# A change to a kernel

A Trainium2 kernel in raw Bass. Each change is traced through the code before it is run; then its result is given, and at the end why.

## The inputs

From the reference program:

~~~python
D_MODEL = 1024
BATCH = 1
SEQ = 256
DEPTH = 2
MEM_LEN = 256
HEAD_DIM = 64
N_SELF_HEADS = 12
N_KV_HEADS_SWA = 3
N_CROSS_HEADS = 4
SWA_WINDOW = 128
BLOCK = 128
ROPE_THETA = 10000.0
D_FF = 3584
N_EXPERTS = 8
TOP_K = 2
RMS_EPS = 1e-6
N_MIXERS = 2
MAX_START = 4096
SELF_W = N_SELF_HEADS * HEAD_DIM
KV_W_SWA = N_KV_HEADS_SWA * HEAD_DIM
CROSS_W = N_CROSS_HEADS * HEAD_DIM
IN_W_SWA = SELF_W + 2 * KV_W_SWA + CROSS_W
IN_W_SB = 3 * SELF_W + CROSS_W
MIX_W = SELF_W + CROSS_W
kernel_name = "hybrid_swa_stickbreak_memx_moe"
_drawn_inputs = setup_inputs
def setup_inputs(seed: int = 0) -> dict:
    key = jax.random.key(seed)
    ks = jax.random.split(key, 32)
    f32 = jnp.float32
    def nrm(k, shape, fan_in):
        return jax.random.normal(k, shape, f32) * (fan_in ** -0.5)
    def gain(k):
        return 1.0 + 0.05 * jax.random.normal(k, (D_MODEL,), f32)
    x = jax.random.normal(ks[0], (BATCH, SEQ, D_MODEL), f32)
    mem = jax.random.normal(ks[1], (BATCH, MEM_LEN, D_MODEL), f32)
    start = jax.random.randint(ks[2], (BATCH, 1), 0, MAX_START, dtype=jnp.int32)
    positions = start + jnp.arange(SEQ, dtype=jnp.int32)[None, :]
    return {
        "x": x,
        "mem": mem,
        "positions": positions,
        "l0_attn_pre_g": gain(ks[3]),
        "l0_mem_g": gain(ks[4]),
        "l0_w_in": nrm(ks[5], (D_MODEL, IN_W_SWA), D_MODEL),
        "l0_w_mem_kv": nrm(ks[6], (D_MODEL, 2 * CROSS_W), D_MODEL),
        "l0_sinks": 0.5 * jax.random.normal(ks[7], (N_SELF_HEADS,), f32),
        "l0_w_out": nrm(ks[8], (MIX_W, D_MODEL), MIX_W),
        "l0_attn_post_g": gain(ks[9]),
        "l0_ffn_pre_g": gain(ks[10]),
        "l0_w_gate": nrm(ks[11], (D_MODEL, D_FF), D_MODEL),
        "l0_w_up": nrm(ks[12], (D_MODEL, D_FF), D_MODEL),
        "l0_w_down": nrm(ks[13], (D_FF, D_MODEL), D_FF),
        "l0_ffn_post_g": gain(ks[14]),
        "l1_attn_pre_g": gain(ks[15]),
        "l1_mem_g": gain(ks[16]),
        "l1_w_in": nrm(ks[17], (D_MODEL, IN_W_SB), D_MODEL),
        "l1_w_mem_kv": nrm(ks[18], (D_MODEL, 2 * CROSS_W), D_MODEL),
        "l1_w_out": nrm(ks[19], (MIX_W, D_MODEL), MIX_W),
        "l1_attn_post_g": gain(ks[20]),
        "l1_ffn_pre_g": gain(ks[21]),
        "l1_w_router": nrm(ks[22], (D_MODEL, N_EXPERTS), D_MODEL),
        "l1_w_gate": nrm(ks[23], (N_EXPERTS, D_MODEL, D_FF), D_MODEL),
        "l1_w_up": nrm(ks[24], (N_EXPERTS, D_MODEL, D_FF), D_MODEL),
        "l1_w_down": nrm(ks[25], (N_EXPERTS, D_FF, D_MODEL), D_FF),
        "l1_ffn_post_g": gain(ks[26]),
    }
def setup_inputs(seed=0):
    import zlib
    import numpy as np
    out = dict(_drawn_inputs(seed))
    spreads = {}
    factors = {'l1_mem_g': 8.0}
    for name, (base, spread) in spreads.items():
        noise = np.random.default_rng([zlib.crc32(name.encode()), seed]).standard_normal(out[name].shape)
        drawn = base * np.exp(spread * noise) if base else spread * noise
        out[name] = __import__('jax').numpy.asarray(drawn.astype(out[name].dtype))
    for name, factor in factors.items():
        out[name] = (out[name] * factor).astype(out[name].dtype)
    return out
~~~

## The kernel

This version passes the check below. Parts that the changes do not touch are left out, as marked.

~~~python
from contextlib import ExitStack
import concourse.bass as bass
from concourse import mybir
P = 128
D = 1024
KD = D // P
S = 256
NT = S // P
HD = 64
NH = 12
NKV = 3
NC = 4
# ... lines 13 to 16 left out
NB = FF // FB
CB = FB // P
NE = 8
CAP = P
MAX_JOBS = NE + NE // 2 - 1
NJ = MAX_JOBS + 1
SLOTS = 2 * S
# ... lines 24 to 27 left out
PW = KD * FB // 2
RAW = 6
CUT = 3
NPC = 6 * NB
# ... lines 32 to 54 left out
NORMS = ["l0_mem_g", "l0_attn_pre_g", "l0_attn_post_g", "l0_ffn_pre_g", "l1_mem_g", "l0_ffn_post_g",
         "l1_attn_pre_g", "l1_attn_post_g", "l1_ffn_pre_g", "l1_ffn_post_g"]
MEM0, PRE0, POST0, FPRE0, MEM1, FPOST0, PRE1, POST1, FPRE1, FPOST1 = range(len(NORMS))
NORM_ORDER = [(MEM0, 0), (MEM0, 1), (PRE0, 0), (PRE0, 1), (POST0, 0), (FPRE0, 0), (POST0, 1), (FPRE0, 1),
              (MEM1, 0), (MEM1, 1), (FPOST0, 0), (PRE1, 0), (FPOST0, 1), (PRE1, 1),
              (POST1, 0), (POST1, 1), (FPRE1, 0), (FPRE1, 1), (FPOST1, 0), (FPOST1, 1)]
NORM_COUNT = {x: n + 1 for n, x in enumerate(NORM_ORDER)}
NG = 2
PAIRS = (4, 5, 0, 1, 2, 3)
# ... lines 64 to 69 stand in the diff
    def __init__(self, filled, drained):
        self.filled, self.drained = filled, drained
        self.count = [0] * len(filled)
        self.at = {}
    def fill(self, label, bank, j=0):
        n = self.count[bank]
# ... lines 76 to 78 left out
    def full(self, label, j=0):
        bank, n = self.at[label]
        return self.filled[bank], n + j * TURN[bank]
    def empty(self, label, j=0):
        bank, n = self.at[label]
        return self.drained[bank], n + j * TURN[bank]
    def full_sem(self, label):
        return self.filled[self.at[label][0]]
    def empty_sem(self, label):
        return self.drained[self.at[label][0]]
def trunk(nc, t):
    with ExitStack() as ctx:
        def sb(name, shape, dt=F32):
            return ctx.enter_context(nc.sbuf_tensor(name, shape, dt))
        def sem(name):
            return ctx.enter_context(nc.semaphore(name))
        raw = sb("raw", [P, RAW, PW])
        w_hi = sb("w_hi", [P, CUT, PW], F32R)
        w_lo = sb("w_lo", [P, CUT, PW], F32R)
        x_hi = sb("x_hi", [P, KD, S], F32R)
        x_lo = sb("x_lo", [P, KD, S], F32R)
        h_hi = sb("h_hi", [P, 2, FB], F32R)
        h_lo = sb("h_lo", [P, 2, FB], F32R)
        hres = sb("hres", [P, NT, D])
# ... lines 103 to 107 left out
        gains = sb("gains", [P, NG, D])
        work = sb("work", [P, 5632])
        ident = sb("ident", [P, P])
# ... lines 111 to 118 left out
        before = work[:, P:2 * P]
# ... lines 120 to 131 left out
        rstd = sb("rstd", [P, len(NORMS), NT])
# ... lines 133 to 159 left out
        job_f = sb("job_f", [P, 4])
        job_i = sb("job_i", [P, 4], I32)
        entry = sb("entry", [P, NT, 2, 4], I32)
        blank = sb("blank", [P, NJ, 4], I32)
        table_in = blank
        goal_of = sb("goal_of", [P, NJ], I32)
        token_of = nmax[:, 0:3, :].rearrange("p a b -> p (a b)").bitcast(I32)
        gate_of = recip[:, 0:3, :].rearrange("p a b -> p (a b)")
        idle = sb("idle", [P, 2])
        take_i = sb("take_i", [P, 1], I32)
        give_i = sb("give_i", [P, 1], I32)
        psum = ctx.enter_context(nc.psum_tensor("psum", [P, 8, 512], F32))
        memT = reg_a[:, :].rearrange("p (k s) -> p k s", k=KD)
        xT = reg_b[:, :].rearrange("p (k s) -> p k s", k=KD)
        probs = reg_a[:, :].rearrange("p (u b h k) -> p u b h k", u=2, b=2, h=2)
        probsT0 = reg_b[:, :].rearrange("p (u b h k q) -> p u b h k q", u=2, b=2, h=2, k=2)
        probsT1 = xn[:, :, :].rearrange("p u (b h k q) -> p u b h k q", b=2, h=2, k=2)
        rope_q = xn[:, 0, :].rearrange("p (u c) -> p u c", u=2)
# ... lines 178 to 181 left out
        qT = work[:, 0:1536].rearrange("p (c s) -> p c s", c=6)
        kT = work[:, 1536:3072].rearrange("p (c s) -> p c s", c=6)
        v = work[:, 3072:4608].rearrange("p (t c) -> p t c", t=NT)
        kmT = work[:, 4608:5120].rearrange("p (c s) -> p c s", c=2)
        vm = work[:, 5120:5632].rearrange("p (t c) -> p t c", t=NT)
        qcT = mixT[:, 6:8, :]
        kdup = mixT[:, 0:3, :].rearrange("p k s -> p (k s)").rearrange("p (t g u c) -> p t g u c", t=NT, g=NKV, u=2)
        act0 = work[:, 0:1024].rearrange("p (t c) -> p t c", t=2)
        hid0 = work[:, 1024:3072].rearrange("p (u t c) -> p u t c", u=2, t=NT)
        act1 = act0
        hid1 = work[:, 1024:2048].rearrange("p (u c) -> p u c", u=2)
# ... lines 193 to 199 stand in the diff
        part0, part1 = xn, memb
        spare = reg_a[:, :].rearrange("p (t d) -> p t d", t=NT)
        xs = nc.dram_tensor("xs", (S, D), F32, kind="Internal").ap()
        ys = nc.dram_tensor("ys", (SLOTS + P, D), F32, kind="Internal").ap()
        table = nc.dram_tensor("table", (NJ * P, 4), I32, kind="Internal").ap()
        def unit(u, layer, i, tt):
# ... lines 206 to 212 left out
        def bank(b, lo=0, hi=512):
            return psum[:, b, lo:hi]
        filled = [sem(f"bank{b}_filled") for b in range(8)]
        drained = [sem(f"bank{b}_drained") for b in range(8)]
        raw_full = [sem(f"raw{s}_full") for s in range(RAW)]
        hi_ok = sem("hi_ok")
        lo_ok = sem("lo_ok")
        used = sem("used")
        part_hi = sem("part_hi")
        x_in, mem_in = [[sem(f"{name}{tt}_in") for tt in range(NT)] for name in ("x", "mem")]
        small_in = sem("small_in")
        first_x_gain_in = sem("first_x_gain_in")
        gain_in = [sem(f"gain{i}_in") for i in range(NG)]
        consts, ident_ok = sem("consts"), sem("ident_ok")
        summed, rstd_ok, scaled, added = sem("summed"), sem("rstd_ok"), sem("scaled"), sem("added")
        act_chain, dve_chain, pool_chain = sem("act_chain"), sem("dve_chain"), sem("pool_chain")
        angles, sines = sem("angles"), sem("sines")
        roped = sem("roped")
        max_ok, norm_ok = sem("max_ok"), sem("norm_ok")
        soft_a, soft_b, stick_a, stick_b = sem("soft_a"), sem("soft_b"), sem("stick_a"), sem("stick_b")
        silu_ok = sem("silu_ok")
        gap_ok, gexp_ok, chosen_ok, tables_ok = sem("gap_ok"), sem("gexp_ok"), sem("chosen_ok"), sem("tables_ok")
        pick_ok = sem("pick_ok")
        silu1_ok = sem("silu1_ok")
        stored = sem("stored")
        rows_out, blank_ok, entries_ok = sem("rows_out"), sem("blank_ok"), sem("entries_ok")
        moved, table_back, table_ok = sem("moved"), sem("table_back"), sem("table_ok")
# ... lines 240 to 246 stand in the diff
            w = w.rearrange("(k p) n -> p k n", p=P)
            return [w[:, 4 * half:4 * half + 4, lo:hi] for half in range(2)]
        def down_rows(w, b):
            w = w[b * FB:(b + 1) * FB, :].rearrange("(p c) n -> p c n", c=CB)
            return [w[:, 2 * half:2 * half + 2, :] for half in range(2)]
        pieces = []
# ... lines 253 to 255 left out
        place = {x: n for n, x in enumerate(pieces)}
        assert len(pieces) == NPC
# ... lines 258 to 262 left out
        for lo, hi in IN0:
            loads += cols(t["l0_w_in"], lo, hi)
        for lo in (0, 512):
            loads += cols(t["l0_w_out"], lo, lo + 512)
# ... lines 267 to 285 left out
        job_free = {}
# ... lines 287 to 291 left out
        def cut0_parts(i):
            lo, hi = CUT0_COLS[i]
            return [x[:, CUT0_SLOT[i], lo:hi] for x in (w_hi, w_lo)]
        def cut0_raw(i):
            lo, hi = CUT0_COLS[i]
# ... lines 297 to 313 left out
        def _(pe):
# ... lines 315 to 334 left out
            def turn(norm, tag, banks, tiles=range(NT), src=xn):
                for tt in tiles:
                    pe.wait_ge(scaled, NORM_COUNT[norm, tt])
# ... lines 338 to 345 left out
            def turned(tag, tt=None):
                for u in range(NT):
                    if tt in (None, u):
                        for hf in range(2):
                            pe.wait_ge(*bk.empty((tag, u, hf)))
            def memory_kv(layer, srcT, banks):
# ... lines 352 to 354 left out
                for half in range(2):
# ... lines 356 to 365 left out
                    for tt in range(NT):
                        for k in ks:
                            ins = pe.matmul(bank(banks[1], tt * 256, (tt + 1) * 256),
                                            srcT[:, k, tt * P:(tt + 1) * P], w.at(k, 256, 512),
                                            start=(tt == 0 and k == 0), stop=(k == KD - 1),
                                            skip_group_check=True)
# ... lines 372 to 380 left out
            def in_block(tag, banks, i, half):
# ... lines 382 to 393 left out
                if half == 0:
                    ins.then_inc(used, 1)
# ... lines 396 to 425 left out
            def scores(u, layer, i, tt, q, k, keys):
                lo, hi = keys
# ... lines 428 to 453 left out
            def weigh(u, i, nk, val, kt0, bb=None):
                bb = 6 + u % 2 if bb is None else bb
                begin(("o", u), bb)
                for b in range(2):
                    pe.wait_ge(*bk.empty(("pT", u, b)))
# ... lines 459 to 500 left out
            for label in (("qT", "a", 0), ("qT", "a", 1), ("kT", 0), ("kT", 1), ("in", "k", 0), ("in", "k", 1)):
                pe.wait_ge(*bk.empty(label))
            def unit_scores(unit):
                u, layer, i, tt, q, k, keys, val, kt0 = unit
                if (i, tt) == (1, 0):
                    for x in range(NT):
                        pe.wait_ge(*bk.empty(("qT", "b", x)))
                if (i, tt) == (NKV, 0):
                    for label in (("qcT", 0), ("kmT", 0), ("vm", 0)):
                        pe.wait_ge(*bk.empty(label))
# ... lines 511 to 528 left out
            for i in range(NKV):
                pe.wait_ge(*bk.empty(("o", UNITS0[NT * i][0])))
# ... lines 531 to 533 left out
            for i in range(NKV):
                pe.wait_ge(*bk.empty(("o", UNITS0[NT * i + 1][0])))
            mix_part(0, 1, {0: w[0]}, head_k, 2)
            weigh_unit(UNITS0[-1])
            pe.wait_ge(*bk.empty(("o", UNITS0[-2][0])))
            mix_part(0, 0, w, memory_k, 0)
            pe.wait_ge(*bk.empty(("o", UNITS0[-1][0])))
# ... lines 541 to 544 left out
            def gate_up(kind, b, tt, halves=range(2)):
# ... lines 546 to 549 left out
                for half in halves:
# ... lines 551 to 557 left out
                    if half == 0 and tt == NT - 1:
                        ins.then_inc(used, 1)
# ... lines 560 to 565 left out
            def turn_hidden(b, tt):
                pe.wait_ge(*bk.empty(("u0", b, tt)))
# ... lines 568 to 572 left out
            def down(b, tt):
# ... lines 574 to 576 left out
                pe.wait_ge(*bk.empty(("h0T", b, tt)))
                for half in range(2):
# ... lines 579 to 589 left out
                    if tt == NT - 1:
                        if b == NB - 1 and half == 1:
                            cut_free[m] = bk.full(("y0", tt, 1))
                        else:
                            ins.then_inc(used, 1)
# ... lines 595 to 670 left out
            def stick_scores(p):
                for b in range(2):
# ... lines 673 to 675 left out
                    pe.matmul(bank(bb, 0, 256), kT[r, p, 0:P], qT[r, p, :], start=True, stop=False,
                              skip_group_check=True)
# ... lines 678 to 703 left out
            def drained_all(*labels):
                for label in labels:
                    pe.wait_ge(*bk.empty(label))
# ... lines 707 to 765 left out
            ins.then_inc(used, 1)
# ... lines 767 to 773 left out
            ins.then_inc(used, 1)
# ... lines 775 to 830 left out
            n_jobs = pe.value_load(job_i[0:1, 3:4], min_val=NE, max_val=MAX_JOBS)
            for hf in range(2):
                pe.wait_ge(*bk.empty(("pre-gather", hf)))
            def expert_job(j, last):
                def jbegin(label, b):
                    pe.wait_ge(*bk.fill(label, b, j))
                def jcut(m, kind):
                    pe.wait_ge(lo_ok, NPC * j + (BASE + m + 1))
                    return cut_at(m, kind)
                def use(ins, m):
                    ins.then_inc(used, 1)
# ... lines 842 to 858 left out
                def expert_turn(b):
                    jbegin(("T", b), 7)
                    pe.wait_ge(*bk.empty(("u", b), j))
# ... lines 862 to 865 left out
                def expert_down(b, half):
# ... lines 867 to 869 left out
                    if half == 0:
                        pe.wait_ge(*bk.empty(("T", b), j))
# ... lines 872 to 885 left out
                def next_rows():
                    pe.wait_ge(rows_in, 16 * j + 16)
                    for hf in range(2):
                        jbegin(("gather", hf), 4 + hf)
                        for c in range(4):
                            k = 4 * hf + c
                            ins = pe.transpose(bank(4 + hf, c * P, (c + 1) * P), x_rows[:, k * P:(k + 1) * P],
                                               ident[:, :])
                        end(ins, ("gather", hf))
                for b in range(NB):
                    expert_rows("g", b)
                    if last and b == 0:
                        pe.wait_ge(pick_last_ok, 1)
                        begin(("pickT",), 6)
                        for tt in range(NT):
                            ins = pe.transpose(bank(6, tt * P, (tt + 1) * P), pick_last[:, tt, :], ident[:, :])
                        end(ins, ("pickT",))
# ... lines 903 to 905 left out
                    if b >= 1:
                        expert_down(b - 1, 0)
                        if b == NB - 1:
                            expert_turn(b)
                            if not last:
                                next_rows()
                        expert_down(b - 1, 1)
                expert_down(NB - 1, 0)
                expert_down(NB - 1, 1)
                if not last:
                    for hf in range(2):
# ... lines 917 to 929 stand in the diff
            assert tuple(bk.count[b] - base[b] for b in range(8)) == TURN
            assert n_used[0] - used_before == USED_TURN
            bk.count = list(base)
            n_used[0] = used_before
            expert_job(n_jobs - 1, True)
        @block.scalar
        def _(act):
# ... lines 937 to 941 left out
            def copy(label, out, src, scale=None):
                act.wait_ge(*bk.full(label))
                act.activation(out, src, ACT.Copy, scale=1.0 if scale is None else scale)\
                    .then_inc(bk.empty_sem(label), 1)
            def square_sum(norm, tt, out, src):
                act.activation(out, src, ACT.Square, accum_out=ssq[:, norm, tt:tt + 1]).then_inc(summed, 1)
# ... lines 948 to 952 left out
            def exps(u, i, layer, nk):
                K = nk * P
                if u >= 2 and u != UNITS1[0][0] and u != UNITS1[1][0]:
                    for b in range(2):
                        act.wait_ge(*bk.full(("pT", u - 2, b)))
# ... lines 958 to 960 left out
                for b in range(2):
# ... lines 962 to 966 left out
                    ins.then_inc(bk.empty_sem(("s", u, b)), 1)
# ... lines 968 to 992 left out
            def raise_part(label, out, src, j=0):
                act.wait_ge(*bk.full(label, j))
                act.activation(out, src, ACT.Copy).then_inc(part_hi, 1)
            def cut_high(m, n, round_no, free):
# ... lines 997 to 999 left out
                act.activation(w_hi[:, m % CUT, :], raw[:, n % RAW, :], ACT.Copy).then_inc(hi_ok, 1)
# ... lines 1001 to 1003 left out
            def cut_high_in(i):
                n = 2 + i
                act.wait_ge(raw_full[n % RAW], 16 * (n // RAW + 1))
                if i >= CUT:
                    act.wait_ge(*cut0_free[(0, 1, 2, 3, 3)[i - CUT]])
                act.activation(cut0_parts(i)[0], cut0_raw(i), ACT.Copy).then_inc(hi_ok, 1)
# ... lines 1010 to 1018 left out
            for tt in range(NT):
                act.wait_ge(x_in[tt], 16)
                act.wait_ge(*bk.full(("mem0T", tt, 1)))
# ... lines 1022 to 1050 left out
            def post_norm(norm, tt, labels, out):
                for hf in range(2):
                    act.wait_ge(*bk.full(labels + (tt, hf)))
                at = bk.at[labels + (tt, 0)][0]
                square_sum(norm, tt, out[:, tt, :], psum[:, at:at + 2, :].rearrange("p a b -> p (a b)"))
            def pre_norm(norm, tt, n_added):
                act.wait_ge(added, n_added + tt + 1)
# ... lines 1058 to 1065 left out
            for tt in range(NT):
                act.wait_ge(*bk.full(("f0T", tt, 1)))
                square_sum(MEM1, tt, xn[:, tt, :], memb[:, tt, :])
            for i, (kind, b, half) in enumerate(pieces):
                tt = half
                if kind == "g":
                    label = ("g0", b, tt)
                    act.wait_ge(*bk.full(label))
                    if b >= 1:
                        act.wait_ge(*bk.empty(("u0", b - 1, tt)))
                    act.activation(act0[:, tt, :], bank(bk.at[label][0]), ACT.Silu)\
                        .then_inc(bk.empty_sem(label), 1)
# ... lines 1078 to 1085 left out
            def cut_high1st(i):
                n = cut1_load(i)
                act.wait_ge(raw_full[n % RAW], 16 * (n // RAW + 1))
                act.wait_ge(*(cut_free[NPC - CUT + i] if i < CUT else cut1_free[CUT1_AFTER[i]]))
                act.activation(cut1_parts(i)[0], raw[:, n % RAW, cut1_cols(i)], ACT.Copy).then_inc(hi_ok, 1)
# ... lines 1091 to 1103 left out
            def log_terms(*pairs):
                for p in pairs:
                    for b in range(2):
                        act.wait_ge(*bk.full(("z", p, b)))
                    if p in PAIR_BEFORE:
                        act.wait_ge(*bk.full(("zc", PAIR_BEFORE[p], 1)))
# ... lines 1110 to 1115 left out
            def stick_exp(p):
                for b in range(2):
                    act.wait_ge(*bk.full(("zc", p, b)))
                if p in PAIR_BEFORE:
                    act.wait_ge(*bk.full(("os", PAIR_BEFORE[p])))
                for b in range(2):
                    ins = act.activation(stick[:, p % 2, b, :], bank(2 * (p % 2) + b, 0, 384), ACT.Exp)
                    ins.then_inc(bk.empty_sem(("zc", p, b)), 1)
# ... lines 1124 to 1167 left out
            def cut_high1(j, m):
# ... lines 1169 to 1171 left out
                else:
                    last = job_free[i]
# ... lines 1174 to 1176 left out
            post_norm(POST1, 0, ("mix", 1), spare)
            post_norm(POST1, 1, ("mix", 1), spare)
# ... lines 1179 to 1182 left out
            for m in range(1, CUT):
# ... lines 1184 to 1192 left out
            n_jobs = act.value_load(job_i[0:1, 3:4], min_val=NE, max_val=MAX_JOBS)
            def expert_job(j, last):
                def full(label):
                    act.wait_ge(*bk.full(label, j))
                for i, (kind, b, half) in enumerate(pieces):
                    if (kind, half) == ("g", 1):
                        full(("g", b))
                        act.activation(act1[:, b % 2, :], bank(bk.at["g", b][0]), ACT.Silu)\
                            .then_inc(bk.empty_sem(("g", b)), 1)
                        if b >= 1:
                            raise_part(("T", b - 1), h_hi[:, (b - 1) % 2, :], bank(7), j)
# ... lines 1204 to 1214 stand in the diff
                        act.activation(y_sb[:, 0:512], bank(0), ACT.Copy, scale=gate_of[:, bass.ds(j, 1)])\
                            .then_inc(bk.empty_sem(("y", 0)), 1)
                    if not last or i + CUT < NPC:
                        cut_high1(j, i + CUT)
            with act.Fori(0, n_jobs - 1) as j:
# ... lines 1220 to 1227 stand in the diff
            def link(ins):
                links[0] += 1
                ins.then_inc(dve_chain, 1)
                dve.wait_ge(dve_chain, links[0])
            def copy(label, out, src, scale=None):
                dve.wait_ge(*bk.full(label))
                ins = dve.tensor_copy(out, src) if scale is None else \
                    dve.tensor_scalar(out, src, scale, None, ALU.mult)
                ins.then_inc(bk.empty_sem(label), 1)
            def inverse_rms(norm, tt):
                dve.wait_ge(rstd_ok, NORM_COUNT[norm, tt])
            def gain_here(norm, tt):
                if tt == 0 and norm == PRE0:
                    dve.wait_ge(first_x_gain_in, 16)
                elif tt == 0:
                    dve.wait_ge(gain_in[norm % NG], 16 * (norm // NG + (norm % NG != PRE0)))
            def scale_rows(norm, tt, out, src):
                gain_here(norm, tt)
                inverse_rms(norm, tt)
                ins = dve.scalar_tensor_tensor(out=out, in0=src, scalar=rstd[:, norm, tt:tt + 1],
                                               in1=gains[:, norm % NG, :], op0=ALU.mult, op1=ALU.mult)
                ins.then_inc(scaled, 1)
                dve.wait_ge(scaled, NORM_COUNT[norm, tt])
# ... lines 1251 to 1255 left out
            def add_normed(norm, tt, out, src):
                dve.tensor_tensor(out[:, tt, :], src, gains[:, norm % NG, :], ALU.mult).then_inc(scaled, 1)
                dve.wait_ge(scaled, NORM_COUNT[norm, tt])
                inverse_rms(norm, tt)
                dve.scalar_tensor_tensor(out=hres[:, tt, :], in0=out[:, tt, :], scalar=rstd[:, norm, tt:tt + 1],
                                         in1=hres[:, tt, :], op0=ALU.mult, op1=ALU.add).then_inc(added, 1)
            def post_norm(norm, tt, labels, out):
                at = bk.at[labels + (tt, 0)][0]
                gain_here(norm, tt)
                dve.wait_ge(summed, NORM_COUNT[norm, tt])
                add_normed(norm, tt, out, psum[:, at:at + 2, :].rearrange("p a b -> p (a b)"))
                for hf in range(2):
                    dve.sem_inc(bk.empty_sem(labels + (tt, hf)), 1)
            def pre_norm(norm, tt, src):
                scale_rows(norm, tt, xn[:, tt, :], src[:, tt, :])
            def row_max(u, layer, i, tt, nk):
                K = nk * P
                for b in range(2):
                    dve.wait_ge(*bk.full(("s", u, b)))
# ... lines 1275 to 1281 left out
                else:
                    dve.tensor_scalar(nmax[:, u, :], nmax[:, u, :], -SCALE, None, ALU.mult).then_inc(max_ok, 1)
            def normalise(u, layer, i, nk):
                for b in range(2):
                    dve.wait_ge(*bk.empty(("s", u, b)))
# ... lines 1287 to 1311 left out
            def lower_part(label, out, src, high, j=None):
                n_part[0] += 1
                dve.wait_ge(part_hi, n_part[0] if j is None else n_part[0] + 9 * j)
                dve.tensor_tensor(out, src, high.bitcast(F32), ALU.subtract).then_inc(bk.empty_sem(label), 1)
            def cut_rest(m, n, count):
                dve.wait_ge(hi_ok, count)
                dve.tensor_tensor(w_lo[:, m % CUT, :], raw[:, n % RAW, :],
                                  w_hi[:, m % CUT, :].bitcast(F32), ALU.subtract).then_inc(lo_ok, 1)
            def lower_turned(tag, tt):
                for hf in range(2):
                    label = (tag, tt, hf)
                    part = (slice(None), slice(4 * hf, 4 * hf + 4), slice(tt * P, (tt + 1) * P))
                    lower_part(label, x_lo[part], bank(bk.at[label][0]).rearrange("p (c s) -> p c s", c=4),
                               x_hi[part])
            def cut_rest_in(i):
                dve.wait_ge(hi_ok, i + 1)
                hi, lo = cut0_parts(i)
                dve.tensor_tensor(lo, cut0_raw(i), hi.bitcast(F32), ALU.subtract).then_inc(lo_ok, 1)
# ... lines 1330 to 1363 left out
            for n, (tag, tt) in enumerate(ROPE):
# ... lines 1365 to 1370 left out
                dve.wait_ge(*bk.full(label))
# ... lines 1372 to 1378 left out
                ins.then_inc(bk.empty_sem(label), 1)
                dve.wait_ge(*bk.empty(label))
                if tag == "b":
                    dve.wait_ge(*bk.full(("qT", "a", tt)))
# ... lines 1383 to 1408 left out
            for i, (kind, b, half) in enumerate(pieces):
# ... lines 1410 to 1415 left out
                if kind == "u":
                    label = ("u0", b, tt)
                    dve.wait_ge(*bk.empty(("g0", b, tt)))
                    dve.wait_ge(*bk.full(label))
                    dve.tensor_tensor(hid0[:, b % 2, tt, :].rearrange("p (c q) -> p q c", c=CB),
                                      act0[:, tt, :].rearrange("p (q c) -> p q c", c=CB),
                                      bank(bk.at[label][0]).rearrange("p (q c) -> p q c", c=CB),
                                      ALU.mult).then_inc(bk.empty_sem(label), 1)
# ... lines 1424 to 1426 left out
            def cut_rest1st(i):
                n = cut1_load(i)
                dve.wait_ge(hi_ok, BASE1 + i + 1)
                hi, lo = cut1_parts(i)
                dve.tensor_tensor(lo, raw[:, n % RAW, cut1_cols(i)], hi.bitcast(F32), ALU.subtract).then_inc(lo_ok, 1)
# ... lines 1432 to 1442 left out
            def softplus(p):
                x = soft[:, p % 2, :, :]
                dve.wait_ge(soft_a, PAIR_COUNT[p])
                for b in range(2):
                    dve.scalar_tensor_tensor(out=x[:, b, :], in0=bank(2 * (p % 2) + b, 0, 384), scalar=0.0,
                                             in1=x[:, b, :], op0=ALU.max, op1=ALU.add)\
                        .then_inc(bk.empty_sem(("z", p, b)), 1)
                for b in range(2):
                    dve.wait_ge(*bk.empty(("z", p, b)))
# ... lines 1452 to 1457 left out
            def stick_clear(p):
                for b in range(2):
                    dve.wait_ge(*bk.empty(("zc", p, b)))
                clear(stick[:, p % 2, :, :]).then_inc(stick_b, 1)
            def mix_low(u, tt):
                part = [x[:, 1, :].rearrange("p (c s) -> p c s", c=2)[:, :, tt * P:(tt + 1) * P]
# ... lines 1464 to 1466 left out
            def stick_low(p):
                hi, lo = mix1(p, slice(0, S))
# ... lines 1469 to 1519 left out
            dve.wait_ge(*bk.full(("logits",)))
            dve.tensor_copy(logits[:, :, :], bank(0, 0, NT * NE).rearrange("p (t e) -> p t e", t=NT))\
                .then_inc(bk.empty_sem(("logits",)), 1)
            dve.wait_ge(*bk.empty(("logits",)))
# ... lines 1524 to 1540 left out
            dve.wait_ge(*bk.full(("rank",)))
            dve.tensor_copy(over[:, 0, :], bank(5, 2 * NE, 3 * NE))
            dve.scalar_tensor_tensor(out=rank[:, :, :], in0=bank(5, 0, NT * NE).rearrange("p (t e) -> p t e", t=NT),
                                     scalar=1.0, in1=chosen[:, :, :], op0=ALU.add, op1=ALU.mult)\
                .then_inc(bk.empty_sem(("rank",)), 1)
            dve.wait_ge(*bk.empty(("rank",)))
# ... lines 1547 to 1563 left out
            def gathered(label, hf, j=None):
                part = (slice(None), slice(4 * hf, 4 * hf + 4), slice(None))
# ... lines 1566 to 1593 left out
            link(dve.tensor_scalar(last_f[:, :], job_f[:, 3:4], -1.0, -float(CAP), ALU.add, ALU.mult))
            link(dve.tensor_scalar(row_f[:, :, :], row_f[:, :, :], last_f[:, 0:1], None, ALU.add))
# ... lines 1596 to 1598 left out
            for tt in range(NT):
                ins = dve.scalar_tensor_tensor(out=pick_last[:, tt, :], in0=iota_s[:, :], scalar=row_f[:, tt, 1:2],
                                               in1=pick_last[:, tt, :], op0=ALU.is_equal, op1=ALU.add)
            ins.then_inc(pick_last_ok, 1)
            dve.wait_ge(tables_ok, 1)
            n_jobs = dve.value_load(job_i[0:1, 3:4], min_val=NE, max_val=MAX_JOBS)
            parts_before = n_part[0]
            def expert_job(j, last):
                def full(label):
                    dve.wait_ge(*bk.full(label, j))
                for i, (kind, b, half) in enumerate(pieces):
                    if (kind, half) == ("g", 1) and b >= 1:
                        lower_part(("T", b - 1), h_lo[:, (b - 1) % 2, :], bank(7), h_hi[:, (b - 1) % 2, :], j)
                    if (kind, half) == ("u", 1):
                        dve.wait_ge(*bk.empty(("g", b), j))
                        full(("u", b))
                        dve.tensor_tensor(hid1[:, b % 2, :].rearrange("p (c q) -> p q c", c=CB),
                                          act1[:, b % 2, :].rearrange("p (q c) -> p q c", c=CB),
                                          bank(bk.at["u", b][0]).rearrange("p (q c) -> p q c", c=CB),
                                          ALU.mult).then_inc(bk.empty_sem(("u", b)), 1)
                    if (kind, b, half) == ("d", NB - 2, 0):
                        lower_part(("T", NB - 1), h_lo[:, (NB - 1) % 2, :], bank(7), h_hi[:, (NB - 1) % 2, :], j)
# ... lines 1621 to 1632 stand in the diff
                        dve.tensor_scalar(y_sb[:, 512:1024], bank(1), gate_of[:, bass.ds(j, 1)], None, ALU.mult)\
                            .then_inc(bk.empty_sem(("y", 1)), 1)
                    if not last or i + CUT < NPC:
                        cut_rest(i + CUT, i + CUT, NPC * j + (BASE + i + CUT + 1))
            with dve.Fori(0, n_jobs - 1) as j:
# ... lines 1638 to 1654 stand in the diff
            def link(ins):
                links[0] += 1
                ins.then_inc(pool_chain, 1)
                pool.wait_ge(pool_chain, links[0])
            def load_gain(n):
                g = t[NORMS[n]].rearrange("(a d) -> a d", a=1).to_broadcast((P, D))
                pool.dma_start(gains[:, n % NG, :], g).then_inc(gain_in[n % NG], 16)
            load_gain(MEM0)
            def where(m, lo, cmp, fill, step, ch):
                x = m[:, lo:lo + P]
                return pool.affine_select(out=x, in_=x, compare_op=cmp, fill=fill, base=0, pattern=[[step, P]],
                                          channel_multiplier=ch)
            def inverse_rms(norm, tt):
                x = rstd[:, norm, tt:tt + 1]
                pool.wait_ge(summed, NORM_COUNT[norm, tt])
                link(pool.tensor_scalar(x, ssq[:, norm, tt:tt + 1], 1.0 / D, EPS, ALU.mult, ALU.add))
                pool.tensor_tensor(x, x, mhalf[:, 0:1], ALU.pow).then_inc(rstd_ok, 1)
            pool.memset(mhalf[:, :], -0.5)
            link(pool.memset(ident[:, :], 0.0))
            where(ident, 0, ALU.not_equal, 1.0, -1, 1).then_inc(ident_ok, 1)
            for tt in range(NT):
                inverse_rms(MEM0, tt)
# ... lines 1677 to 1702 left out
            def expert_rows():
                pool.wait_ge(blank_ok, 16)
                pool.wait_ge(entries_ok, 1)
                for tt in range(NT):
                    for c in range(2):
                        pool.indirect_dma_start(
                            out=table, out_offset=bass.IndirectOffsetOnAxis(ap=row_i[:, tt, c:c + 1], axis=0),
# ... lines 1710 to 1715 left out
                link(pool.tensor_copy(gate_of[:, :].unsqueeze(2), table_in[:, :, 2:3].bitcast(F32)))
                pool.sem_inc(table_ok, 1)
                pool.wait_ge(rows_out, 16 * NT)
                pool.wait_ge(tables_ok, 1)
                n_jobs = pool.value_load(job_i[0:1, 3:4], min_val=NE, max_val=MAX_JOBS)
                pool.wait_ge(cleared, 16 * (SLOTS // P))
                with pool.Fori(0, n_jobs - 1) as j:
                    pool.wait_ge(*bk.full(("gather", 1), j - 1))
                    pool.tensor_copy(take_i[:, :], token_of[:, bass.ds(j + 1, 1)]).then_inc(index_ok, 1)
                    pool.wait_ge(index_ok, 2 * j + 1)
                    pool.tensor_tensor(idle[:, 0:1], mhalf[:, :], mhalf[:, :], ALU.add)
                    pool.indirect_dma_start(
                        out=x_rows, out_offset=None, in_=xs,
                        in_offset=bass.IndirectOffsetOnAxis(ap=take_i[:, 0:1], axis=0)).then_inc(rows_in, 16)
                    pool.wait_ge(moved, 16 * j + TABLED)
                    pool.tensor_copy(give_i[:, :], goal_of[:, bass.ds(j, 1)]).then_inc(index_ok, 1)
                    pool.wait_ge(index_ok, 2 * j + 2)
                    for hf in range(2):
                        pool.wait_ge(*bk.empty(("y", hf), j))
                    pool.tensor_tensor(idle[:, 1:2], mhalf[:, :], mhalf[:, :], ALU.add)
# ... lines 1736 to 1741 stand in the diff
                if tt == NT - 1 and norm + NG < len(NORMS) and norm != POST1:
                    pool.wait_ge(scaled, NORM_COUNT[norm, tt])
                    load_gain(norm + NG)
                if (norm, tt) == (FPRE1, NT - 1):
                    for u in range(NT):
                        pool.wait_ge(scaled, NORM_COUNT[norm, u])
                        pool.dma_start(xs[u * P:(u + 1) * P, :], xn[:, u, :]).then_inc(rows_out, 16)
                    load_gain(POST1 + NG)
                    expert_rows()
        @block.sync
        def _(sp):
            for tt in range(NT):
                sp.dma_start(memb[:, tt, :], t["mem"][0, tt * P:(tt + 1) * P, :]).then_inc(mem_in[tt], 16)
            def load(n, src):
                _, c, w = src.shape
                sp.dma_start(raw_at(n, c, w), src).then_inc(raw_full[n % RAW], 16)
            def clear_rows():
                sp.wait_ge(zeros_ok, 1)
                for q in range(SLOTS // P):
                    sp.dma_start(ys[q * P:(q + 1) * P, :], zeros).then_inc(cleared, 16)
            for m in range(NPC):
# ... lines 1763 to 1769 left out
            for tt in range(NT):
                sp.dma_start(hres[:, tt, :], t["x"][0, tt * P:(tt + 1) * P, :]).then_inc(x_in[tt], 16)
# ... lines 1772 to 1775 left out
            with nc.allow_non_contiguous_dma(reason="256 positions and 12 sinks"):
                sp.dma_start(pos_i[:, :], t["positions"].rearrange("a (t p) -> p (a t)", p=P)).then_inc(small_in, 16)
                sp.dma_start(sinks[:, :], t["l0_sinks"].rearrange("(a h) -> a h", a=1).to_broadcast((P, NH)))\
                    .then_inc(small_in, 16)
                sp.dma_start(wr[:, :, :], t["l1_w_router"].rearrange("(k p) e -> p k e", p=P)).then_inc(small_in, 16)
            clear_rows()
            for n, src in enumerate(loads[RAW:], RAW):
                sp.wait_ge(*free_after[n - RAW])
                load(n, src)
            def expert_load(e, m, free):
                kind, b, half = pieces[m]
                sp.wait_ge(*free)
                if (kind, b, half) == ("d", 0, 0):
                    sp.sem_inc(sp_step, 1)
                if kind == "d":
                    w = t["l1_w_down"][bass.ds(e, 1), b * FB:(b + 1) * FB, :]
                    src = w.rearrange("e (p c) n -> p (e c) n", c=CB)[:, 2 * half:2 * half + 2, :]
                else:
                    w = t["l1_w_gate" if kind == "g" else "l1_w_up"]
                    src = w[bass.ds(e, 1), 4 * half * P:4 * (half + 1) * P, b * FB:(b + 1) * FB]\
                        .rearrange("e (k p) n -> p (e k) n", p=P)
                load(m, src)
            def cut_of(j, m):
                return lo_ok, NPC * j + (BASE + m - RAW + 1)
            for m in range(RAW):
                expert_load(0, m, free_after[PRE + m - RAW])
            with sp.Fori(0, NE - 1) as j:
                for m in range(RAW, NPC):
                    expert_load(j, m, cut_of(j, m))
                for m in range(RAW):
                    expert_load(j + 1, m, cut_of(j, NPC + m))
            for m in range(RAW, NPC):
                expert_load(NE - 1, m, cut_of(NE - 1, m))
            sp.wait_ge(tables_ok, 1)
            n_jobs = sp.value_load(job_i[0:1, 3:4], min_val=NE, max_val=MAX_JOBS)
            with sp.If(n_jobs > NE):
                with sp.Fori(NE, n_jobs) as j:
                    e = sp.value_load(job_i[0:1, bass.ds(j - NE, 1)], min_val=0, max_val=NE - 1)
                    for m in range(NPC):
# ... lines 1815 to 1826 stand in the diff
        "l1_w_router", "l1_w_gate", "l1_w_up", "l1_w_down", "l1_ffn_post_g"]
def kernel(**inputs):
    import numpy as np
    import concourse.bacc as bacc
    from concourse.bass_utils import run_bass_kernel_spmd
    nc = bacc.Bacc("TRN2", target_bir_lowering=False, num_devices=1)
# ... lines 1833 to 1837 left out
    t["out"] = nc.dram_tensor("out", (1, S, D), F32, kind="ExternalOutput").ap()
# ... lines 1839 to 1841 left out
~~~

## The check

Each version is built for the chip and then run in the instruction-level simulator with its race detector on. The run must end, and the outputs must be finite and agree with the reference within bounds. A version can fail by a data race, a semaphore race, a deadlock, NaN or inf, wrong values, a read of memory that it has not written, or a refusal by the build. The simulator fills memory that was never written with NaN and refuses most reads of bytes that still belong to an earlier tile.

## Change 1, to the kernel above

~~~diff
--- before.py
+++ after.py
@@ -64,6 +64,7 @@
 PAIR_COUNT = {p: n + 1 for n, p in enumerate(PAIRS)}
 PAIR_BEFORE = {p: PAIRS[n - 2] for n, p in enumerate(PAIRS) if n >= 2}
 MIX1 = (6, 4)
+STORES = (((0, D),), ((0, D // 2), (D // 2, D)))
 TURN = (1, 1, 4, 4, 4, 4, 0, 7)
 USED_TURN = 27
 class Banks:
@@ -193,7 +194,11 @@
         pick = work[:, 2560:2816].rearrange("p (t s) -> p t s", t=NT)
         x_rows = work[:, 3072:4096]
         pick_last = work[:, 2816:3072].rearrange("p (t s) -> p t s", t=NT)
-        pickT = work[:, 2048:2304].rearrange("p (t s) -> p t s", t=NT)
+        pickT = x_hi[:, 0:2, P:2 * P]
+        ident_r = x_hi[:, 2, P:2 * P]
+        y_parts = [x[:, 4:8, :].rearrange("p k s -> p (k s)") for x in (x_hi, x_lo)]
+        whole_parts = [x[:, 0, :].rearrange("p (t d) -> p t d", t=NT) for x in (w_hi, w_lo)]
+        last_free = NPC - CUT
         zeros = mixT[:, 0:4, :].rearrange("p k s -> p (k s)")
         picked_hi, picked_lo = x_hi[:, :, 0:CAP], x_lo[:, :, 0:CAP]
         y_sb = work[:, 4096:5120]
@@ -240,7 +245,8 @@
         rows_in, index_ok = sem("rows_in"), sem("index_ok")
         zeros_ok, cleared, pick_last_ok = sem("zeros_ok"), sem("cleared"), sem("pick_last_ok")
         parts_in = [sem(f"parts{tt}_in") for tt in range(NT)]
-        whole = sem("whole")
+        whole_in = [sem(f"whole{tt}_in") for tt in range(NT)]
+        whole_hi, whole_lo, y_hi_ok = sem("whole_hi"), sem("whole_lo"), sem("y_hi_ok")
         sp_step = sem("sp_step")
         bk = Banks(filled, drained)
         def cols(w, lo, hi):
@@ -917,13 +923,21 @@
                         pe.wait_ge(*bk.empty(("gather", hf), j))
                     return
                 pe.wait_ge(*bk.empty(("pickT",)))
-                for hf in range(2):
-                    pe.wait_ge(*bk.empty(("y", hf), j))
                 for tt in range(NT):
+                    pe.wait_ge(whole_lo, tt + 1)
                     for hf in range(2):
                         jbegin(("back", tt, hf), 2 + 2 * tt + hf)
-                        ins = pe.matmul(bank(2 + 2 * tt + hf), pickT[:, tt, :], y_sb[:, hf * 512:(hf + 1) * 512],
-                                        start=True, stop=True)
+                        for n, x in enumerate(whole_parts):
+                            pe.matmul(bank(2 + 2 * tt + hf), ident_r, x[:, tt, hf * 512:(hf + 1) * 512],
+                                      start=(n == 0), stop=False, skip_group_check=True)
+                    for hf in range(2):
+                        cs = slice(hf * 512, (hf + 1) * 512)
+                        pe.wait_ge(y_hi_ok, hf + 1)
+                        pe.matmul(bank(2 + 2 * tt + hf), pickT[:, tt, :], y_parts[0][:, cs],
+                                  start=False, stop=False, skip_group_check=True)
+                        pe.wait_ge(*bk.empty(("y", hf), j))
+                        ins = pe.matmul(bank(2 + 2 * tt + hf), pickT[:, tt, :], y_parts[1][:, cs],
+                                        start=False, stop=True, skip_group_check=True)
                         end(ins, ("back", tt, hf))
             with pe.Fori(0, n_jobs - 1) as j:
                 expert_job(j, False)
@@ -1204,11 +1218,23 @@
                     if (kind, b, half) == ("d", NB - 2, 0):
                         raise_part(("T", NB - 1), h_hi[:, (NB - 1) % 2, :], bank(7), j)
                     if last and (kind, b, half) == ("d", 0, 0):
+                        act.activation(ident_r, ident[:, :], ACT.Copy)
                         copy(("pickT",), pickT, bank(6, 0, 256).rearrange("p (t s) -> p t s", t=NT))
                     if (kind, b, half) == ("d", NB - 2, 1) and not last:
                         for hf in range(2):
                             gathered(("gather", hf), hf, j)
-                    if i == NPC - 1:
+                    if last and i == NPC - 2:
+                        act.wait_ge(used, job_free[last_free] + USED_TURN * j)
+                        for tt in range(NT):
+                            act.wait_ge(whole_in[tt], 16)
+                            act.activation(whole_parts[0][:, tt, :], part0[:, tt, :], ACT.Copy).then_inc(whole_hi, 1)
+                    if last and i == NPC - 1:
+                        for hf in range(2):
+                            full(("y", hf))
+                            act.wait_ge(table_ok, 1)
+                            act.activation(y_parts[0][:, hf * 512:(hf + 1) * 512], bank(hf), ACT.Copy,
+                                           scale=gate_of[:, bass.ds(j, 1)]).then_inc(y_hi_ok, 1)
+                    elif i == NPC - 1:
                         act.wait_ge(table_ok, 1)
                         act.wait_ge(moved, 16 * j + TABLED)
                         full(("y", 0))
@@ -1220,8 +1246,10 @@
                 expert_job(j, False)
             expert_job(n_jobs - 1, True)
             for tt in range(NT):
-                act.wait_ge(whole, NT + tt + 1)
-                square_sum(FPOST1, tt, spare[:, tt, :], part0[:, tt, :])
+                for hf in range(2):
+                    act.wait_ge(*bk.full(("back", tt, hf), n_jobs - 1))
+                square_sum(FPOST1, tt, spare[:, tt, :],
+                           psum[:, 2 + 2 * tt:4 + 2 * tt, :].rearrange("p a b -> p (a b)"))
         @block.vector
         def _(dve):
             links = [0]
@@ -1621,12 +1649,21 @@
                     if (kind, b, half) == ("d", NB - 2, 1) and not last:
                         for hf in range(2):
                             gathered(("gather", hf), hf, j)
+                    if last and i == NPC - 2:
+                        for tt in range(NT):
+                            dve.wait_ge(whole_hi, tt + 1)
+                            dve.tensor_tensor(whole_parts[1][:, tt, :], part0[:, tt, :],
+                                              whole_parts[0][:, tt, :].bitcast(F32), ALU.subtract).then_inc(whole_lo, 1)
                     if last and i == NPC - 1:
-                        for tt in range(NT):
-                            dve.wait_ge(parts_in[tt], 32)
-                            dve.tensor_tensor(part0[:, tt, :], part0[:, tt, :], part1[:, tt, :], ALU.add)\
-                                .then_inc(whole, 1)
-                    if i == NPC - 1:
+                        dve.wait_ge(table_ok, 1)
+                        for hf in range(2):
+                            cs = slice(hf * 512, (hf + 1) * 512)
+                            dve.wait_ge(y_hi_ok, hf + 1)
+                            dve.scalar_tensor_tensor(out=y_parts[1][:, cs], in0=bank(hf),
+                                                     scalar=gate_of[:, bass.ds(j, 1)],
+                                                     in1=y_parts[0][:, cs].bitcast(F32), op0=ALU.mult,
+                                                     op1=ALU.subtract).then_inc(bk.empty_sem(("y", hf)), 1)
+                    elif i == NPC - 1:
                         dve.wait_ge(table_ok, 1)
                         dve.wait_ge(moved, 16 * j + TABLED)
                         full(("y", 1))
@@ -1638,17 +1675,19 @@
                 expert_job(j, False)
             n_part[0] = parts_before
             expert_job(n_jobs - 1, True)
-            for tt in range(NT):
-                dve.wait_ge(whole, tt + 1)
+            gain_here(FPOST1, 0)
+            for tt in range(NT):
                 for hf in range(2):
                     dve.wait_ge(*bk.full(("back", tt, hf), n_jobs - 1))
-                dve.tensor_tensor(part0[:, tt, :], part0[:, tt, :],
-                                  psum[:, 2 + 2 * tt:4 + 2 * tt, :].rearrange("p a b -> p (a b)"), ALU.add)\
-                    .then_inc(whole, 1)
-            for tt in range(NT):
-                gain_here(FPOST1, tt)
-                dve.wait_ge(whole, NT + tt + 1)
-                add_normed(FPOST1, tt, part1, part0[:, tt, :])
+                dve.tensor_tensor(part1[:, tt, :], psum[:, 2 + 2 * tt:4 + 2 * tt, :].rearrange("p a b -> p (a b)"),
+                                  gains[:, FPOST1 % NG, :], ALU.mult).then_inc(scaled, 1)
+            for tt in range(NT):
+                dve.wait_ge(scaled, NORM_COUNT[FPOST1, tt])
+                inverse_rms(FPOST1, tt)
+                for lo, hi in STORES[tt]:
+                    dve.scalar_tensor_tensor(out=hres[:, tt, lo:hi], in0=part1[:, tt, lo:hi],
+                                             scalar=rstd[:, FPOST1, tt:tt + 1], in1=hres[:, tt, lo:hi],
+                                             op0=ALU.mult, op1=ALU.add).then_inc(added, 1)
         @block.gpsimd
         def _(pool):
             links = [0]
@@ -1736,6 +1775,10 @@
                     pool.indirect_dma_start(
                         out=ys, out_offset=bass.IndirectOffsetOnAxis(ap=give_i[:, 0:1], axis=0),
                         in_=y_sb, in_offset=None).then_inc(moved, 16)
+                for tt in range(NT):
+                    pool.wait_ge(parts_in[tt], 16)
+                    pool.dma_start(part0[:, tt, :], ys[S + tt * P:S + (tt + 1) * P, :], accum_op=ALU.add)\
+                        .then_inc(whole_in[tt], 16)
             for norm, tt in NORM_ORDER:
                 if norm != MEM0:
                     inverse_rms(norm, tt)
@@ -1815,12 +1858,14 @@
                         expert_load(e, m, cut_of(j, m))
             sp.wait_ge(moved, 16 * (n_jobs - 1) + TABLED)
             for tt in range(NT):
-                for c, part in enumerate((part0, part1)):
-                    sp.dma_start(part[:, tt, :], ys[c * S + tt * P:c * S + (tt + 1) * P, :]).then_inc(parts_in[tt], 16)
-            for tt in range(NT):
-                sp.wait_ge(added, 6 + tt + 1)
-                sp.dma_start(t["out"][0, tt * P:(tt + 1) * P, :], hres[:, tt, :]).then_inc(stored, 16)
-            sp.wait_ge(stored, 16 * NT)
+                sp.dma_start(part0[:, tt, :], ys[tt * P:(tt + 1) * P, :]).then_inc(parts_in[tt], 16)
+            n_stored = 0
+            for tt in range(NT):
+                for lo, hi in STORES[tt]:
+                    n_stored += 1
+                    sp.wait_ge(added, 6 + n_stored)
+                    sp.dma_start(t["out"][0, tt * P:(tt + 1) * P, lo:hi], hres[:, tt, lo:hi]).then_inc(stored, 16)
+            sp.wait_ge(stored, 16 * n_stored)
 _INS = ["x", "mem", "positions", "l0_attn_pre_g", "l0_mem_g", "l0_w_in", "l0_w_mem_kv", "l0_sinks", "l0_w_out",
         "l0_attn_post_g", "l0_ffn_pre_g", "l0_w_gate", "l0_w_up", "l0_w_down", "l0_ffn_post_g",
         "l1_attn_pre_g", "l1_mem_g", "l1_w_in", "l1_w_mem_kv", "l1_w_out", "l1_attn_post_g", "l1_ffn_pre_g",
~~~

### Trace

1. Hunks in order.
 - `STORES` is a tuple of column ranges.
 - Views: `pickT` and `ident_r` move to `x_hi` columns 128:256. `y_parts` are `x_hi` and `x_lo` [:, 4:8, :]. `whole_parts` are slot 0 of `w_hi` and `w_lo`. `last_free` is 39.
 - Semaphores: `whole` is dropped; `whole_in` (2), `whole_hi`, `whole_lo`, `y_hi_ok` are added.
 - PE tail: four F32R matmuls per bank, banks 2 to 5.
 - ACT: `ident_r` copy, high parts of `part0` and y, final square-sum read from PSUM.
 - DVE: low parts, final gain multiply read from PSUM, residual add in halves.
 - Pool: accumulating DMA of ys rows S.. into `part0`.
 - SP: one load per tile, three stores.

2. Shapes. PW = 8*512/2 = 2048, so `w_hi[:, 0, :]` as (t d) with t=2 gives two rows of 1024. `x[:, 4:8, :]` is 4*256 = 1024 columns. `pickT` is 2 by 128 at k 0 and 1, and `ident_r` is 128 at k 2. `y_parts` starts at k 4, so those three do not overlap. No SBUF is added. Four more semaphores leave the total below the 256 on the core, of which some are reserved.

3. Does `ident_r` or `pickT` hit picked rows? `picked_hi` is `x_hi[:, :, 0:CAP]`, columns 0:128; the new views use 128:256. Disjoint. `y_parts` does cover `picked_hi` at k 4 to 7. ACT writes it only after `full(("y", hf))`, whose last matmul follows every gate and up matmul in PE program order, and matmuls complete in order. DVE writes `y_parts[1]` only after `y_hi_ok`. Closed.

4. Slot 0 of the weights. Pieces 39, 40, 41 lie in slots 0, 1, 2. Piece 39 is ("d", 5, 1). The 27 `used` increments per job fit 14 from gate and up first halves, 7 from down half 0 and 6 from down half 1, with the last piece signalled by the y banks. `job_free[39]` is therefore a count by that reckoning; the lines that store it are left out. `act.wait_ge(used, job_free[last_free] + USED_TURN * j)` frees the high slot, and DVE's low write follows through `whole_hi`. No cut of the last job uses slot 0 after m=39, because `i + CUT < NPC` ends at m=41, i=38.

5. Can ACT at i=40 stall for ever on `whole_in`? It needs Pool's accumulate, which needs `parts_in`, which needs SP past `moved >= 16*(n_jobs-1)+TABLED`. SP first issues m=41 of the last job, which waits on the cut of piece 35, made by DVE at i=32. Pool's last loop trip is job n_jobs-2, whose y parts are drained in the looped job. ACT's raise of ("T", 6) is at i=38, before the block, so PE can reach piece 39 and the final downs. No cycle.

6. The DMA into `part0`. SP loads ys[tt*P..] and increments `parts_in[tt]` by 16. Pool waits 16, then adds ys[S+tt*P..] with `accum_op=ALU.add`. The Trainium skill's page on DMA says an accumulating DMA is SWDGE only and must wait for an earlier DMA on the same bytes; it is issued from Pool and it waits. The scatters to ys are complete by SP's `moved` wait, so Pool's read is ordered through `parts_in`. All 512 rows were cleared, so no NaN comes from unwritten rows. ACT waits `whole_in[tt]`, and DVE reads `part0` after `whole_hi`.

7. Numerics. hi is the F32R rounding of the value and lo is value minus hi. For y, DVE forms bank*gate minus hi with one PSUM input and one SBUF input, which is legal. `pickT` and the identity hold 0 and 1. Each bank gets start on the first whole part, then whole low, y high, y low: sum = whole + picked y. Both operands of each matmul are F32R.

8. y banks in the last job. ACT reads bank hf and increments `y_hi_ok`; DVE waits `y_hi_ok >= hf+1`, reads the same bank and increments its drained semaphore once, matching TURN 1. PE waits `empty(("y", hf), j)` before the low matmul. The `ident_r` copy precedes the `pickT` copy on ACT's FIFO, and PE waits for the latter. While DVE reads bank 0, ACT may read bank 1, a different bank. Closed.

9. Final counters. `added` stands at 6 after POST0, FPOST0 and POST1. DVE adds 1 for tile 0 and 2 for tile 1; SP waits 7, 8, 9 and finally `stored` 48. `scaled` reaches 19 and 20, as NORM_COUNT of FPOST1 demands. Gain slot 1 holds FPOST1 by `load_gain(POST1 + NG)`, awaited by `gain_here`. `part1` is `memb`, now written only by DVE, after PE's last results.

10. Final PSUM reads. ACT runs, for each tt, `act.wait_ge(*bk.full(("back", tt, hf), n_jobs - 1))` for both hf and then `square_sum(..., psum[:, 2 + 2 * tt:4 + 2 * tt, :])`. DVE runs the same two waits and then `dve.tensor_tensor(part1[:, tt, :], psum[:, 2 + 2 * tt:4 + 2 * tt, :] ...)`. For tt=0 both wake on the same filled semaphores of banks 2 and 3 and read 1024 columns of them. Does anything order the two? DVE's only other wait before this read is `gain_here(FPOST1, 0)`, a DMA that finished long ago. ACT waits for nothing from DVE after `full`. Tile 1 on banks 4 and 5 is the same. Nothing orders them.

11. Is a read beside a read harmless? The Trainium skill's PSUM page says that ScalarE and VectorE reads of one bank and quadrant at the same time raise `PSUM_COLLISION` and can return wrong data. The earlier `post_norm` on DVE holds `dve.wait_ge(summed, NORM_COUNT[norm, tt])` before its `add_normed` reads PSUM. That wait adds nothing for the rstd value, since `inverse_rms` follows and Pool itself waits on `summed`, nor for the later `sem_inc` of the drained banks. What it does provide is keeping ACT's read and DVE's read of the two banks apart. The removed final block needed no such wait: ACT read `part0` from SBUF and only DVE read these banks. The new block moves both reads to PSUM without the wait.

12. Weighing. Slots, counts, DMA ordering and the deadlock question close. The one open fault is the unordered ACT and DVE reads of banks 2 and 3, then 4 and 5. They are released by the same semaphores, so overlap is nearly sure in time. It remains uncertain only whether the check counts a pair of reads as a bank conflict; the shape of `post_norm` suggests that it does. The forecast is a PSUM bank conflict at the last norm.

Verdict before the run: it fails with a data race (chance of passing: 33 in 100).

### Result

The version failed with a data race.

~~~text
PsumBankConflict: PSUM bank conflict (core 0): Activation READ(psum) and the earlier DVE READ(psum) both use PSUM bank 2, partitions 0-31, and nothing orders them: the earlier instruction is DVE instruction #848 and engine Activation is only synchronized with DVE instructions through #847.
Prior Instruction I-6948 : DVE TensorTensor wait:S[bank3_filled]>=R[DVE_tmp_6944] out=[dt.float32@memb_set:[[2048, 128], [1, 1024]]] in=[dt.float32@psum_set+1024:[[4096, 128], [1, 1024]], dt.float32@gains_set+1024:[[2048, 128], [1, 1024]]] op=AluOpType.mult  update:S[scaled]++1
Current Instruction I-5650 : ACT Activation wait:S[bank3_filled]>=R[Activation_tmp_5646] out=[dt.float32@reg_a_set:[[2048, 128], [1, 1024]], dt.float32@ssq_set+18:[[20, 128], [1, 1]]] in=[dt.float32@psum_set+1024:[[4096, 128], [1, 1024]], 0, 1, 0] func=ActivationFunctionType.Square  update:S[summed]++1
~~~

## Trying a fix

Steps 10 and 11 found this fault: DVE's TensorTensor (I-6948) and ACT's Square (I-5650) both read PSUM bank 2 with no order between them. DVE must wait for `summed` before each tile's read, as `post_norm` does; banks 4 and 5 need it too.

~~~diff
--- before.py
+++ after.py
@@ -1680,4 +1680,5 @@
                 for hf in range(2):
                     dve.wait_ge(*bk.full(("back", tt, hf), n_jobs - 1))
+                dve.wait_ge(summed, NORM_COUNT[FPOST1, tt])
                 dve.tensor_tensor(part1[:, tt, :], psum[:, 2 + 2 * tt:4 + 2 * tt, :].rearrange("p a b -> p (a b)"),
                                   gains[:, FPOST1 % NG, :], ALU.mult).then_inc(scaled, 1)
~~~

ACT's `square_sum` raises `summed` to 19 and then 20, so DVE reads banks 2 and 3 after ACT has left them, and likewise 4 and 5. ACT waits for nothing from DVE after the back matmuls, so no cycle forms. The second increment follows the first on ACT, so the count is safe. What remains is a hidden fault in the last additions, stores or values, which seems unlikely. Chance of passing: 90 in 100.

The patched version passed the check.

The pass confirms that ordering DVE's two reads behind ACT's ends the conflict and that no second fault shows in this check; the patched version was not run on a chip. The patch cures the fault, for both tiles, and keeps the whole change. It gives up the overlap of the two reads of one tile, which the bank rule forbids; ACT may still square tile 1 while DVE multiplies tile 0. The two `full` waits left before the new wait are redundant but harmless.

## Why change 1 failed

The rule that decides the case stands on the Trainium skill's PSUM page: two engines may not access one bank and quadrant at once, reads against reads included.

Before the change ACT read `part0` from SBUF, and only DVE read these banks, so waiting for the matmuls was enough.

The fault is real on a chip wherever the two reads overlap in time: that page reports the collision error (status 1004) and mostly wrong data for colliding reads, ScalarE with VectorE included. The two reads start from one release. Not run on a chip.

The trace in hindsight. Step 10 decided it, and it holds. Step 11 supplied the rule and the contrast with `post_norm`, whose `summed` wait is what the patched version adds.

One phrase is loose: step 1's "residual add in halves" holds for tile 1 only, since `STORES[0]` is one whole range, as step 9 counts it.

Step 4 rested on left-out lines: the 14+7+6 split of `used`, the identity of piece 39, and `job_free`.

The result settles step 12's doubt: a pair of reads does count as a conflict. Tile 1, on banks 4 and 5, is not named by the message, but the same lines read it. The patched version orders it as well, and no run tested that tile alone.

To carry over. When a change lets two engines access one PSUM bank and quadrant, reads included, check that one engine's access waits for the other's completion; a shared wait on the producing matmul does not order the two.
